# A change to a kernel

A Trainium2 kernel in Tile for eight cores. Each change is traced through the code before it is run; then its result is given, and at the end why.

## The inputs

From the reference program:

~~~python
D_MODEL = 2048
BATCH = 1
SEQ = 256
DEPTH = 2
N_MIXERS = 2
N_POOL_LAYERS = (DEPTH + 1) // 2
N_ATTN_LAYERS = DEPTH // 2
POOL_WINDOWS = (2, 4, 8, 16)
N_POOL_GROUPS = len(POOL_WINDOWS)
POOL_GROUP = D_MODEL // N_POOL_GROUPS
DIFF_HEAD_DIM = 128
N_DIFF_HEADS = D_MODEL // (2 * DIFF_HEAD_DIM)
V_HEAD_DIM = 2 * DIFF_HEAD_DIM
Q_BLOCK = 128
D_FF = int(math.ceil((8 * D_MODEL / 3) / 256) * 256)
RMS_EPS = 1e-6
kernel_name = "hybrid_pool_diffattn_alibi_swiglu"
_drawn_inputs = setup_float32
def setup_float32(seed: int = 0) -> dict:
    key = jax.random.key(0)
    ks = jax.random.split(key, 20)
    f32 = jnp.float32
    D = D_MODEL
    def nrm(k, shape, fan_in):
        return jax.random.normal(k, shape, f32) * (fan_in ** -0.5)
    def gain(k, shape):
        return 1.0 + 0.02 * jax.random.normal(k, shape, f32)
    return {
        "x": jax.random.normal(ks[0], (BATCH, SEQ, D), f32),
        "norm_mix": gain(ks[1], (DEPTH, D)),
        "norm_ffn": gain(ks[2], (DEPTH, D)),
        "pool_w": nrm(ks[3], (N_POOL_LAYERS, N_POOL_GROUPS, POOL_GROUP, POOL_GROUP), POOL_GROUP),
        "pool_scale": gain(ks[4], (N_POOL_LAYERS, D)),
        "w_qkv": nrm(ks[5], (N_ATTN_LAYERS, D, 3 * D), D),
        "lambda_q1": 0.1 * jax.random.normal(ks[6], (N_ATTN_LAYERS, DIFF_HEAD_DIM), f32),
        "lambda_k1": 0.1 * jax.random.normal(ks[7], (N_ATTN_LAYERS, DIFF_HEAD_DIM), f32),
        "lambda_q2": 0.1 * jax.random.normal(ks[8], (N_ATTN_LAYERS, DIFF_HEAD_DIM), f32),
        "lambda_k2": 0.1 * jax.random.normal(ks[9], (N_ATTN_LAYERS, DIFF_HEAD_DIM), f32),
        "subln_g": gain(ks[10], (N_ATTN_LAYERS, V_HEAD_DIM)),
        "w_o": nrm(ks[11], (N_ATTN_LAYERS, D, D), D),
        "w_gate": nrm(ks[12], (DEPTH, D, D_FF), D),
        "w_up": nrm(ks[13], (DEPTH, D, D_FF), D),
        "w_down": nrm(ks[14], (DEPTH, D_FF, D), D_FF),
        "final_norm": gain(ks[15], (D,)),
    }
def setup_float32(seed=0):
    import zlib
    import numpy as np
    out = dict(_drawn_inputs(seed))
    spreads = {}
    factors = {'norm_ffn': 3.201,
     'pool_scale': 3.328,
     'lambda_k2': 2.774,
     'subln_g': 6.351,
     'final_norm': 2.749}
    for name, (base, spread) in spreads.items():
        noise = np.random.default_rng([zlib.crc32(name.encode()), seed]).standard_normal(out[name].shape)
        drawn = base * np.exp(spread * noise) if base else spread * noise
        out[name] = __import__('jax').numpy.asarray(drawn.astype(out[name].dtype))
    for name, factor in factors.items():
        out[name] = (out[name] * factor).astype(out[name].dtype)
    return out
def setup_inputs():
    return {k: jnp.asarray(v).astype(jnp.bfloat16) for k, v in setup_float32(0).items()}
~~~

## The kernel

This version passes the check below.

~~~python
import math
from contextlib import ExitStack
import ml_dtypes
import numpy as np
import concourse.bass as bass
from concourse import mybir
BF = mybir.dt.bfloat16
F32 = mybir.dt.float32
ALU = mybir.AluOpType
ACTF = mybir.ActivationFunctionType
AX = mybir.AxisListType
ET = mybir.EngineType
D = 2048
S = 256
DFF = 5632
FS = DFF // 8
NK = D // 128
EPS = 1e-6
WINDOWS = (2, 4, 8, 16)
LAMBDA_INIT = 0.8 - 0.6 * math.exp(-0.3 * 1)
NEG = -1.0e30
def input_shard_spec():
    ax = ("core_a", "core_b", "hbm")
    pair = ("core_a", "core_b")
    return {
        "x": (None, None, pair),
        "norm_mix": (None, pair),
        "norm_ffn": (None, ax),
        "pool_w": (None, pair, None, "hbm"),
        "pool_scale": (None, ax),
        "w_o": (None, None, ax),
        "w_gate": (None, None, ax),
        "w_up": (None, None, ax),
        "w_down": (None, None, ax),
        "final_norm": (ax,),
    }
def _tables():
    bf = ml_dtypes.bfloat16
    pool = np.zeros((8, 128, 2, S), np.float32)
    for c in range(8):
        w = WINDOWS[c // 2]
        a = np.zeros((S, S), np.float32)
        for t in range(S):
            lo = max(0, t - w + 1)
            a[t, lo : t + 1] = 1.0 / min(t + 1, w)
        a -= np.eye(S, dtype=np.float32)
        pool[c] = a.T.reshape(2, 128, S).transpose(1, 0, 2)
    bias = np.zeros((8, 2, 2, S), np.float32)
    for c in range(8):
        sl = 2.0 ** (-(c + 1))
        pos = np.arange(S, dtype=np.float32)
        bias[c, 0, 0] = -sl * pos
        bias[c, 1, 0] = 1.0
        bias[c, 0, 1] = 1.0
        bias[c, 1, 1] = sl * pos
    cst = np.zeros((128, 256), np.float32)
    cst[:, :128] = np.eye(128)
    cst[:, 128:] = np.where(np.arange(128)[None, :] > np.arange(128)[:, None], NEG, 0.0)
    return pool.astype(bf), bias.astype(bf), cst.astype(bf)
UP = (5, 0, 1, 2, 3, 4)
DOWN = (0, 1, 2, 5, 3, 4)
def kernel(tc, ins, outs):
    nc = tc.nc
    pool_np, bias_np, cst_np = _tables()
    pool_tab = nc.inline_tensor(pool_np, name="pool_tab")
    bias_tab = nc.inline_tensor(bias_np, name="bias_tab")
    cst_tab = nc.inline_tensor(cst_np, name="cst_tab")
    x = ins["x"]
    out = outs[0]
    groups = [list(range(8))]
    pid = nc.sync.partition_id()
    pid_pe = nc.tensor.partition_id()
    pid_dve = nc.vector.partition_id()
    with (
        tc.sbuf_pool(name="wp", bufs=1) as wp,
        tc.sbuf_pool(name="ap", bufs=1) as apool,
        tc.sbuf_pool(name="tp", bufs=2) as tp,
        tc.psum_pool(name="pp", bufs=8) as pp,
        tc.manual_schedule(),
        ExitStack() as stack,
    ):
        def bank(dtype=F32):
            return pp.tile([128, 512 if dtype == F32 else 1024], dtype, tag="bank", name="bank")
        def at(shape, dtype, name, tag=None):
            return apool.tile(shape, dtype, name=name, tag=tag or name)
        def bfv(ap):
            return ap.bitcast(BF)
        xt = at([128, 2, 512], BF, "xt")
        xg = [xt[:, b, :] for b in range(2)]
        pw = at([128, 4, 256], BF, "pw")
        pt = at([128, 2, S], BF, "pt")
        cst = at([128, 256], BF, "cst")
        v0 = at([4, 128], BF, "v0")
        v1 = at([6, 128], BF, "v1")
        v2 = at([8, 128], BF, "v2")
        fg = at([1, 256], BF, "fg")
        brow = at([128, 2, S], BF, "brow")
        nc.scalar.dma_start(out=cst[:], in_=cst_tab[:, :])
        nc.sync.dma_start(out=xt[:], in_=x[0, :, :].rearrange("(b p) f -> p b f", p=128))
        nc.sync.dma_start(out=v0[:], in_=ins["norm_mix"][0, :].rearrange("(a p) -> a p", p=128))
        nc.sync.dma_start(out=pw[:], in_=ins["pool_w"][0, 0, :, :].rearrange("(a p) f -> p a f", p=128))
        evA = [at([128, 8, 128], F32, f"evA{j}") for j in range(2)]
        evB = [at([128, 8, 128], F32, f"evB{j}") for j in range(2)]
        evO = [at([128, 8, 128], F32, f"evO{b}") for b in range(2)]
        evs = [at([128, 8, 2], F32, f"evs{i}") for i in range(6)]
        ag = [at([128, 8, 128], F32, f"ag{i}") for i in range(6)]
        cc = stack.enter_context(
            tc.collective(
                replica_groups=groups, shared_outs=[t[:] for t in (*evA, *evB, *evO, *evs, *ag)], sems=31
            )
        )
        sems = list(cc.sems)
        nc.gpsimd.dma_start(out=v1[0:4, :], in_=ins["norm_ffn"].rearrange("l (a p) -> (l a) p", p=128))
        nc.gpsimd.dma_start(out=v1[4:6, :], in_=ins["pool_scale"][0, :].rearrange("(a p) -> a p", p=128))
        def gather(dst, src):
            s = sems.pop(0)
            inc = cc.remote_dma_broadcast_einops(dst, src, remote_sem=s, repeat="R p f -> S p R f")
            cc.wait_inc(s, inc, acquire=[dst])
        ident = cst[:, 0:128]
        cmask = cst[:, 128:256]
        wsrc = at([128, 512], BF, "wsrc")
        nc.vector.memset(wsrc[:], 0.0)
        dummy = at([128, 1], F32, "dummy")
        nc.vector.memset(dummy[:], 1.0)
        nc.scalar.activation(dummy[:], dummy[:], ACTF.Abs_reciprocal_sqrt)
        ones32 = at([128, 128], F32, "ones32")
        nc.vector.memset(ones32[:], 1.0)
        nc.vector.memset(brow[:], 0.0)
        epsc = at([128, 1], F32, "epsc")
        nc.vector.memset(epsc[:], EPS)
        onesb = at([128, 128], BF, "onesb")
        nc.vector.memset(onesb[:], 1.0)
        mhalf = at([128, 2], F32, "mhalf")
        nc.vector.memset(mhalf[:], -0.5)
        a5 = [at([128, 128], BF, f"a5_{b}") for b in range(2)]
        for b in range(2):
            nc.vector.memset(a5[b][:], 0.0)
        tail_off = nc.vector.snap((pid_dve % 2) * 64)
        ident32 = at([128, 128], F32, "ident32")
        def warm(n):
            pk = bank()
            for _ in range(n):
                nc.tensor.matmul(pk[:], wsrc[:, 0:128], wsrc[:], start=True, stop=True)
        warm(5)
        WINDOW = 5
        stream = []
        pending = []
        def sync_on(d, earlier, reason):
            tc.add_manual_dep(
                d.ins,
                earlier.ins.name,
                mybir.DependencyInfo(mybir.DependencyClass.Sync, mybir.DependencyReason.DATA),
                reason=reason,
            )
        def pump(n=None, after=None, window=WINDOW):
            for _ in range(len(pending) if n is None else n):
                d = pending.pop(0)()
                if after is not None:
                    sync_on(d, after, "weight loads leave room for an exchange")
                    after = None
                if len(stream) >= window:
                    sync_on(d, stream[-window], "bounded number of weight loads in flight")
                stream.append(d)
        def wload(get):
            def go():
                o, i = get()
                return nc.sync.dma_start(out=o, in_=i)
            pending.append(go)
        gu = [{}, {}]
        def plan_gu(l):
            for j in range(2):
                for r0 in range(0, 8, 2):
                    for i in range(2):
                        for h, nm in enumerate(("w_gate", "w_up")):
                            def get(j=j, r0=r0, i=i, h=h, nm=nm):
                                if i == 0 and h == 0:
                                    t = wp.tile([128, 2, 2, FS], BF, tag=f"gu_{j}_{r0}", name=f"gu{l}_{j}_{r0}")
                                    gu[l][(r0, j)] = t[:, 0, :, :]
                                    gu[l][(r0 + 1, j)] = t[:, 1, :, :]
                                src = ins[nm][l, :, :].rearrange("(r j p) f -> j p r f", j=2, p=128)
                                return gu[l][(r0 + i, j)][:, h, :], src[j, :, r0 + i, :]
                            wload(get)
        wd = [{}, {}]
        def plan_wd(l):
            w = ins["w_down"][l, :, :]
            for i in DOWN:
                for h in range(2):
                    def get(i=i, h=h):
                        if h == 0:
                            wd[l][i] = wp.tile([128, 8 if i < 5 else 4, 256], BF, tag=f"wd{i}", name=f"wd{l}_{i}")
                        t = wd[l][i]
                        if i < 5:
                            src = w.rearrange("(r f) c -> f r c", r=8)
                            return t[:, h * 4 : h * 4 + 4, :], src[i * 128 : i * 128 + 128, h * 4 : h * 4 + 4, :]
                        src = w.rearrange("(c two f) d -> two f c d", two=2, f=FS)
                        return t[h * 64 : h * 64 + 64, :, :], src[h, 640:704, :, :]
                    wload(get)
        wq = {}
        def plan_wq():
            for j in range(2):
                for r0 in range(0, 8, 2):
                    for h in range(3):
                        def get(j=j, r0=r0, h=h):
                            if h == 0:
                                t = wp.tile([128, 2, 3, 256], BF, name=f"wq_{j}_{r0}")
                                wq[r0, j, 0] = t
                                wq[(r0, j)] = t[:, 0, :, :]
                                wq[(r0 + 1, j)] = t[:, 1, :, :]
                            t = wq[r0, j, 0]
                            src = ins["w_qkv"][0, :, :].rearrange("(r j p) f -> j p r f", j=2, p=128)
                            return t[:, :, h, :], src[j, :, r0 : r0 + 2, bass.ds(pid * 256 + h * D, 256)]
                        wload(get)
        wo = {}
        def plan_wo():
            for q in range(4):
                def get(q=q):
                    if q == 0:
                        wo[0] = wp.tile([128, 8, 2, 256], BF, name="wo")
                    src = ins["w_o"][0, :, :].rearrange("(r e p) c -> p r e c", r=8, e=2)
                    return wo[0][:, 2 * q : 2 * q + 2, :, :], src[:, 2 * q : 2 * q + 2, :, :]
                wload(get)
        plan_gu(0)
        plan_wd(0)
        plan_wq()
        plan_wo()
        plan_gu(1)
        plan_wd(1)
        pump(3)
        nc.sync.dma_start(out=pt[:], in_=pool_tab[bass.ds(pid, 1), :, :, :].rearrange("o p b t -> p (o b) t"))
        pump(7)
        def rsqrt_mean(dst, ssq, n, name):
            tmp = tp.tile([128, 2], F32, tag="rs_tmp", name=name)
            w = ssq.shape[-1]
            nc.vector.tensor_scalar(tmp[:, :w], ssq, 1.0 / n, EPS, op0=ALU.mult, op1=ALU.add)
            nc.gpsimd.tensor_tensor(dst, tmp[:, :w], mhalf[:, :w], ALU.pow)
        obase = nc.tensor.snap((pid_pe % 2) * 256)
        pays = tp.tile([128, 2], F32, tag="pays", name="pays")
        j1 = tp.tile([128, 512], BF, tag="sq1", name="j1")
        nc.vector.scalar_tensor_tensor(
            j1[:], xg[0], 1.0, xg[0], ALU.mult, ALU.mult, accum_out=pays[:, 0:1]
        )
        j2 = tp.tile([128, 512], BF, tag="sq2", name="j2")
        nc.scalar.activation(j2[:], xg[1], ACTF.Square, accum_out=pays[:, 1:2])
        gather(evs[5][:], pays[:])
        xgT = at([128, 4, S], BF, "xgT")
        xoT = at([128, 2, S], F32, "xoT")
        hTg = at([128, 2, S], F32, "hTg")
        hT = at([128, 2, S], F32, "hT")
        gm = at([128, 4], F32, "gm")
        gv = at([128, 6], F32, "gv")
        sg0 = at([128, 2], F32, "sg0")
        g_ffn0, g_ffn1, p_scale = gv[:, 0:2], gv[:, 2:4], gv[:, 4:6]
        pxg = [bank(BF), bank(BF)]
        pv0 = bank(BF)
        pxo = bank(BF)
        pz = [bank(), bank()]
        pv = bank(BF)
        for b in range(2):
            for ct in range(4):
                nc.tensor.transpose(
                    pxg[b][:, ct * 128 : ct * 128 + 128], xg[b][:, ct * 128 : ct * 128 + 128], ident
                )
        nc.tensor.transpose(pv0[:, 0:4], v0[:], ident[:4, :4])
        for b in range(2):
            for oc in range(2):
                nc.tensor.transpose(
                    pxo[:, oc * 256 + b * 128 : oc * 256 + b * 128 + 128],
                    xg[b][:, bass.ds(obase + oc * 128, 128)],
                    ident,
                )
        nc.tensor.transpose(pv[:, 0:6], v1[:], ident[:6, :6])
        warm(1)
        nc.vector.tensor_copy(gm[:], pv0[:, 0:4])
        nc.vector.tensor_copy(gv[:], pv[:, 0:6])
        for oc in range(2):
            nc.scalar.activation(
                hTg[:, oc, :], pxo[:, oc * 256 : oc * 256 + 256], ACTF.Copy, scale=g_ffn0[:, oc : oc + 1]
            )
        for b in range(2):
            nc.vector.tensor_tensor(
                xgT[:, :, b * 128 : b * 128 + 128],
                pxg[b][:, 0:512].rearrange("p (c t) -> p c t", c=4),
                gm[:].unsqueeze(2).to_broadcast([128, 4, 128]),
                ALU.mult,
            )
        ssx = at([128, 2], F32, "ssx")
        rx = at([128, 2], F32, "rx")
        nc.vector.tensor_reduce(ssx[:], evs[5][:].rearrange("p r b -> p b r"), AX.X, ALU.add)
        nc.vector.tensor_tensor(sg0[:], p_scale, g_ffn0, ALU.mult)
        nc.scalar.activation(rx[:], ssx[:], ACTF.Abs_reciprocal_sqrt, bias=epsc[:], scale=0.5 / D)
        zr = at([128, 2, 256], BF, "zr")
        for b in range(2):
            for ct in range(4):
                nc.tensor.matmul(
                    pz[b][:, 0:256],
                    xgT[:, ct, b * 128 : b * 128 + 128],
                    pw[:, ct, :],
                    start=(ct == 0),
                    stop=(ct == 3),
                )
        nc.vector.tensor_scalar(zr[:, 0, :], pz[0][:, 0:256], rx[:, 0:1], None, op0=ALU.mult)
        nc.scalar.activation(zr[:, 1, :], pz[1][:, 0:256], ACTF.Copy, scale=rx[:, 1:2])
        nc.scalar.copy(xoT[:].rearrange("p a t -> p (a t)"), pxo[:, 0:512])
        nc.scalar.activation(dummy[:], dummy[:], ACTF.Silu)
        py = [bank(), bank()]
        for oc in range(2):
            for kt in range(2):
                nc.tensor.matmul(
                    py[oc][:, 0:S], zr[:, kt, oc * 128 : oc * 128 + 128], pt[:, kt, :], start=(kt == 0), stop=(kt == 1)
                )
        def send_h(j, acc, g, ev):
            pay = tp.tile([128, 128], F32, tag=f"pay{j}", name=f"pay{j}")
            d = nc.vector.scalar_tensor_tensor(
                bfv(pay[:]), acc, g[:, j : j + 1], hTg[:, j, :], ALU.mult, ALU.add
            )
            gather(ev[j][:], pay[:])
            return d
        sent = [send_h(oc, py[oc][:, 0:S], sg0, evA) for oc in range(2)]
        pump(6, after=sent[0])
        nc.sync.dma_start(
            out=v2[6:8, :], in_=ins["norm_mix"][1, bass.ds((pid % 2) * 256, 256)].rearrange("(a p) -> a p", p=128)
        )
        nc.sync.dma_start(out=brow[0:2, :, :], in_=bias_tab[bass.ds(pid, 1), :, :, :].rearrange("o a b t -> a (o b) t"))
        pump(16 + 12)
        for oc in range(2):
            nc.vector.scalar_tensor_tensor(
                hT[:, oc, :], py[oc][:, 0:S], p_scale[:, oc : oc + 1], xoT[:, oc, :], ALU.mult, ALU.add
            )
        nc.gpsimd.dma_start(out=v2[0:2, :], in_=ins["subln_g"][0, :].rearrange("(a p) -> a p", p=128))
        for i, n in enumerate(("lambda_q1", "lambda_k1", "lambda_q2", "lambda_k2")):
            nc.gpsimd.dma_start(out=v2[2 + i : 3 + i, :], in_=ins[n][0:1, :])
        nc.gpsimd.dma_start(out=fg[:], in_=ins["final_norm"].rearrange("(o f) -> o f", o=1))
        def squares():
            sqt = tp.tile([128, 2, S], BF, tag="sqt", name="sqt")
            for j in range(2):
                nc.scalar.activation(sqt[:, j, :], hT[:, j, :], ACTF.Square)
            return sqt
        def send_ssq(sqt, dst):
            ps = bank()
            for b in range(2):
                for j in range(2):
                    nc.tensor.matmul(
                        ps[:, b : b + 1],
                        sqt[:, j, b * 128 : b * 128 + 128],
                        onesb[:, 0:1],
                        start=(j == 0),
                        stop=(j == 1),
                    )
            pays = tp.tile([128, 2], F32, tag="pays", name="pays")
            nc.vector.tensor_copy(pays[:], ps[:, 0:2])
            gather(dst[:], pays[:])
        def token_scales(es, name):
            ss = tp.tile([128, 2], F32, tag="ss", name=name + "ss")
            nc.vector.tensor_reduce(ss[:], es[:].rearrange("p r b -> p b r"), AX.X, ALU.add)
            rc = at([128, 2], F32, name + "rc")
            rsqrt_mean(rc[:], ss[:], D, name + "t")
            dg = tp.tile([128, 2, 128], F32, tag="dg", name=name + "dg")
            for b in range(2):
                nc.vector.tensor_scalar(dg[:, b, :], ident32[:], rc[:, b : b + 1], None, op0=ALU.mult)
            return rc, dg
        def rbc_matmul(dg):
            pb = bank()
            for b in range(2):
                nc.tensor.matmul(pb[:, b * 128 : b * 128 + 128], ones32[:], dg[:, b, :], start=True, stop=True)
            return pb
        def residual_gain(g):
            for j in range(2):
                nc.vector.tensor_scalar(hTg[:, j, :], hT[:, j, :], g[:, j : j + 1], None, op0=ALU.mult)
        agt = at([128, 4, S], BF, "agt")
        def ffn_up(l, ev, es, sqt, mid, pre):
            banks = {i: bank() for i in UP}
            w = gu[l]
            def mm(i, kt, first, last):
                h = bfv(ev[kt[1]][:, kt[0], :])
                if i == 5:
                    for b in range(2):
                        nc.tensor.matmul(
                            banks[5][:, b * 128 : b * 128 + 128],
                            h[:, b * 128 : b * 128 + 128],
                            w[kt][:, :, 640:704],
                            start=(first and b == 0),
                            stop=(last and b == 1),
                        )
                else:
                    f = i * 128
                    nc.tensor.matmul(banks[i][:, 0:256], w[kt][:, 0, f : f + 128], h, start=first, stop=False)
                    nc.tensor.matmul(banks[i][:, 256:512], w[kt][:, 1, f : f + 128], h, start=False, stop=last)
            for r in range(8):
                for i in UP:
                    mm(i, (r, 0), r == 0, False)
                if r == 1:
                    send_ssq(sqt, es)
                if r == 5:
                    mid()
            rc, dg = token_scales(es, f"f{l}")
            rb = at([128, S], F32, "rb")
            for r in range(pre):
                for i in UP:
                    mm(i, (r, 1), False, False)
            for n, i in enumerate(UP):
                for r in range(pre, 8):
                    mm(i, (r, 1), False, r == 7)
                if n == 0:
                    pb = rbc_matmul(dg)
                    for b in range(2):
                        sg = tp.tile([128, 64], BF, tag="sgt", name="sgt")
                        nc.scalar.activation(
                            sg[:], banks[5][:, b * 128 : b * 128 + 64], ACTF.Silu, scale=rc[:, b : b + 1]
                        )
                        nc.vector.scalar_tensor_tensor(
                            a5[b][:, bass.ds(tail_off, 64)],
                            banks[5][:, b * 128 + 64 : b * 128 + 128],
                            rc[:, b : b + 1],
                            sg[:],
                            ALU.mult,
                            ALU.mult,
                        )
                    nc.scalar.copy(rb[:], pb[:, 0:S])
                    continue
                if n == 2:
                    p5 = bank(BF)
                    for b in range(2):
                        nc.tensor.transpose(p5[:, b * 128 : b * 128 + 128], a5[b][:], ident)
                    pay5 = tp.tile([128, 128], F32, tag="pay5", name="pay5")
                    nc.vector.tensor_copy(bfv(pay5[:]), p5[:, 0:S])
                    gather(ag[5][:], pay5[:])
                t = tp.tile([128, 2, S], BF, tag="gu", name="gu")
                nc.vector.tensor_tensor(
                    t[:],
                    banks[i][:].rearrange("p (a t) -> p a t", a=2),
                    rb[:].unsqueeze(1).to_broadcast([128, 2, S]),
                    ALU.mult,
                )
                sg = tp.tile([128, S], BF, tag="sg", name="sg")
                nc.scalar.activation(sg[:], t[:, 0, :], ACTF.Silu)
                paya = tp.tile([128, 128], F32, tag=f"paya{i}", name="paya")
                made = nc.vector.tensor_tensor(bfv(paya[:]), sg[:], t[:, 1, :], ALU.mult)
                gather(ag[i][:], paya[:])
            a = bfv(ag[5][:, :, :]).rearrange("p (c two) t -> p two c t", two=2)
            nc.vector.tensor_tensor(agt[:], a[:, 0, :, :], a[:, 1, :, :], ALU.add)
            return made
        DK = [
            (i, r) for i in DOWN for r in range(8 if i < 5 else 4)
        ]
        def a_k(k):
            return agt[:, k[1], :] if k[0] == 5 else bfv(ag[k[0]][:, k[1], :])
        def finish(j, acc, g, ev):
            d = send_h(j, acc, g, ev)
            nc.vector.tensor_tensor(hT[:, j, :], hT[:, j, :], acc, ALU.add)
            return d
        def attend(aT, vt, b):
            po = bank()
            for eh in range(2):
                for kb in range(b + 1):
                    nc.tensor.matmul(
                        po[:, eh * 128 : eh * 128 + 128],
                        vt[:, kb, eh * 128 : eh * 128 + 128],
                        aT[:, kb * 128 : kb * 128 + 128],
                        start=(kb == 0),
                        stop=(kb == b),
                    )
            return po
        def head_norm(b, po, sq, gs):
            pss = bank()
            for eh in range(2):
                nc.tensor.matmul(
                    pss[:, 0:128], onesb[:], sq[:, eh * 128 : eh * 128 + 128], start=(eh == 0), stop=(eh == 1)
                )
            ro = tp.tile([128, 128], F32, tag="ro", name="ro")
            nc.scalar.activation(ro[:], pss[:, 0:128], ACTF.Abs_reciprocal_sqrt, bias=epsc[:], scale=1.0 / 256)
            payo = tp.tile([128, 128], F32, tag="payo", name="payo")
            for eh in range(2):
                d = nc.vector.scalar_tensor_tensor(
                    bfv(payo[:, eh * 64 : eh * 64 + 64]),
                    po[:, eh * 128 : eh * 128 + 128],
                    gs[:, eh : eh + 1],
                    ro[:],
                    ALU.mult,
                    ALU.mult,
                )
            gather(evO[b][:], payo[:])
            return d
        sqt = squares()
        nc.vector.tensor_copy(ident32[:], ident)
        lam = {}
        def mid0():
            pv2 = bank(BF)
            nc.tensor.transpose(pv2[:, 0:8], v2[:], ident[:8, :8])
            gv2 = at([128, 8], F32, "gv2")
            nc.vector.tensor_copy(gv2[:], pv2[:, 0:8])
            gs = at([128, 2], F32, "gs")
            nc.vector.tensor_scalar(gs[:], gv2[:, 0:2], 1.0 - LAMBDA_INIT, None, op0=ALU.mult)
            lp = at([128, 2], F32, "lp")
            nc.vector.tensor_tensor(lp[:], gv2[:, 2:6:2], gv2[:, 3:7:2], ALU.mult)
            lam.update(g_mix1=gv2[:, 6:8], gs=gs, lp=lp)
            residual_gain(lam["g_mix1"])
        made = ffn_up(0, evA, evs[0], sqt, mid0, 3)
        pump(24 + 4, after=made)
        pl = bank()
        nc.tensor.matmul(pl[:, 0:2], ones32[:], lam["lp"][:], start=True, stop=True)
        le = at([128, 2], F32, "le")
        nc.scalar.activation(le[:], pl[:, 0:2], ACTF.Exp)
        nlam = at([128, 1], F32, "nlam")
        nc.vector.tensor_tensor(nlam[:], le[:, 1:2], le[:, 0:1], ALU.subtract)
        nc.vector.tensor_scalar(nlam[:], nlam[:], -LAMBDA_INIT, None, op0=ALU.add)
        gs = lam["gs"]
        accs = [bank(), bank()]
        def down0(j, pieces):
            for k in DK:
                if k[0] in pieces:
                    nc.tensor.matmul(
                        accs[j][:, 0:S],
                        wd[0][k[0]][:, k[1], j * 128 : j * 128 + 128],
                        a_k(k),
                        start=(k == DK[0]),
                        stop=(k == DK[-1]),
                    )
        down0(0, DOWN[:4])
        down0(1, DOWN[:2])
        down0(0, DOWN[4:])
        finish(0, accs[0][:, 0:S], lam["g_mix1"], evB)
        down0(1, DOWN[2:])
        finish(1, accs[1][:, 0:S], lam["g_mix1"], evB)
        residual_gain(g_ffn1)
        sqt = squares()
        pump(22)
        qb = [bank(), bank(), bank()]
        def qk_mm(c, kt, first, last):
            h = bfv(evB[kt[1]][:, kt[0], :])
            nc.tensor.matmul(qb[c][:, 0:256], wq[kt][:, 0, c * 128 : c * 128 + 128], h, start=first, stop=False)
            nc.tensor.matmul(qb[c][:, 256:512], wq[kt][:, 1, c * 128 : c * 128 + 128], h, start=False, stop=last)
        def v_mm(kt, first, last):
            h = bfv(evB[kt[1]][:, kt[0], :])
            for b in range(2):
                nc.tensor.matmul(
                    qb[2][:, b * 256 : b * 256 + 256],
                    h[:, b * 128 : b * 128 + 128],
                    wq[kt][:, 2, :],
                    start=(first and b == 0),
                    stop=(last and b == 1),
                )
        for r in range(8):
            qk_mm(0, (r, 0), r == 0, False)
            qk_mm(1, (r, 0), r == 0, False)
            v_mm((r, 0), r == 0, False)
            if r == 2:
                send_ssq(sqt, evs[1])
        rcq, dgq = token_scales(evs[1], "q")
        qk = at([128, 2, 2, S], BF, "qk", tag="xgT")
        rbq = at([128, 2, S], F32, "rbq", tag="xoT")
        for c in range(2):
            for r in range(8):
                qk_mm(c, (r, 1), False, r == 7)
            if c == 0:
                pb = rbc_matmul(dgq)
                nc.scalar.activation(rbq[:, 0, :], pb[:, 0:S], ACTF.Copy, scale=128.0**-0.5)
                nc.vector.tensor_copy(rbq[:, 1, :], pb[:, 0:S])
            nc.vector.tensor_tensor(qk[:, c, :, :], qb[c][:].rearrange("p (a t) -> p a t", a=2), rbq[:], ALU.mult)
        for r in range(8):
            v_mm((r, 1), False, r == 7)
        vt = at([128, 2, 256], BF, "vt")
        nc.vector.tensor_scalar(vt[:, 0, :], qb[2][:, 0:256], rcq[:, 0:1], None, op0=ALU.mult)
        nc.scalar.activation(vt[:, 1, :], qb[2][:, 256:512], ACTF.Copy, scale=rcq[:, 1:2])
        sb = [bank(), bank()]
        for b in range(2):
            n = 128 * (b + 1)
            for c in range(2):
                dst = sb[b][:, c * 256 : c * 256 + n]
                qs = slice(b * 128, b * 128 + 128)
                nc.tensor.matmul(dst, qk[:, c, 0, qs], qk[:, c, 1, 0:n], start=(c == 0), stop=False)
                nc.tensor.matmul(dst, brow[:, 0, qs], brow[:, 1, 0:n], start=False, stop=False)
                nc.tensor.matmul(sb[b][:, c * 256 + n - 128 : c * 256 + n], ident, cmask, start=False, stop=(c == 1))
        probs = []
        for b in range(2):
            n = 128 * (b + 1)
            sv = sb[b][:].rearrange("p (c k) -> p c k", c=2)[:, :, 0:n]
            nm = tp.tile([128, 2], F32, tag="nm", name="nm")
            nc.vector.tensor_reduce(nm[:], sv, AX.X, ALU.max, negate=True)
            e = tp.tile([128, 2, S], BF, tag="e", name="e")
            rs = tp.tile([128, 2], F32, tag="rs", name="rs")
            for c in range(2):
                nc.scalar.activation(
                    e[:, c, 0:n], sv[:, c, :], ACTF.Exp, bias=nm[:, c : c + 1], accum_out=rs[:, c : c + 1]
                )
            probs.append((e, rs))
        nc.scalar.activation(dummy[:], dummy[:], ACTF.Abs_reciprocal_sqrt)
        pa = [bank(BF), bank(BF)]
        aT = [tp.tile([128, S], BF, tag="aT", name="aT") for _ in range(2)]
        def mix_probs(b):
            n = 128 * (b + 1)
            e, rs = probs[b]
            ri = tp.tile([128, 2], F32, tag="ri", name="ri")
            nc.vector.reciprocal(ri[:], rs[:])
            rl = tp.tile([128, 1], F32, tag="rl", name="rl")
            nc.vector.tensor_tensor(rl[:], ri[:, 1:2], nlam[:], ALU.mult)
            t = tp.tile([128, S], BF, tag="et", name="et")
            nc.vector.tensor_scalar(t[:, 0:n], e[:, 1, 0:n], rl[:], None, op0=ALU.mult)
            a = tp.tile([128, S], BF, tag="a", name="a")
            nc.vector.scalar_tensor_tensor(a[:, 0:n], e[:, 0, 0:n], ri[:, 0:1], t[:, 0:n], ALU.mult, ALU.add)
            for kb in range(b + 1):
                nc.tensor.transpose(pa[b][:, kb * 128 : kb * 128 + 128], a[:, kb * 128 : kb * 128 + 128], ident)
        sq = [tp.tile([128, 256], BF, tag="jo", name="jo") for _ in range(2)]
        mix_probs(0)
        nc.vector.tensor_copy(aT[0][:, 0:128], pa[0][:, 0:128])
        pos = [attend(aT[0], vt, 0)]
        mix_probs(1)
        nc.scalar.activation(sq[0][:], pos[0][:, 0:256], ACTF.Square)
        nc.vector.tensor_copy(aT[1][:], pa[1][:, 0:256])
        pos.append(attend(aT[1], vt, 1))
        head_norm(0, pos[0], sq[0], gs)
        nc.scalar.activation(sq[1][:], pos[1][:, 0:256], ACTF.Square)
        head_norm(1, pos[1], sq[1], gs)
        nc.scalar.activation(dummy[:], dummy[:], ACTF.Silu)
        warm(5)
        po = [bank(), bank()]
        for b in range(2):
            ob = bfv(evO[b][:, :, :]).rearrange("p r (e t) -> p r e t", e=2)
            for j in range(2):
                for k in range(16):
                    nc.tensor.matmul(
                        po[j][:, b * 128 : b * 128 + 128],
                        wo[0][:, k // 2, k % 2, j * 128 : j * 128 + 128],
                        ob[:, k // 2, k % 2, :],
                        start=(k == 0),
                        stop=(k == 15),
                    )
                if b == 1:
                    sent = finish(j, po[j][:, 0:S], g_ffn1, evA)
        warm(6)
        pump(after=sent)
        sqt = squares()
        gf = at([128, 256], F32, "gf")
        hR = at([128, 2, 256], F32, "hR")
        fg32 = at([1, 256], F32, "fg32")
        def mid1():
            nc.vector.tensor_copy(fg32[:], fg[:])
            pf = bank()
            nc.tensor.matmul(pf[:, 0:256], ones32[0:1, :], fg32[:], start=True, stop=True)
            nc.scalar.copy(gf[:], pf[:, 0:256])
            for b in range(2):
                ph = bank()
                for oc in range(2):
                    nc.tensor.transpose(
                        ph[:, oc * 128 : oc * 128 + 128], hT[:, oc, b * 128 : b * 128 + 128], ident32[:]
                    )
                nc.scalar.copy(hR[:, b, :], ph[:, 0:256])
        ffn_up(1, evA, evs[2], sqt, mid1, 0)
        nc.scalar.activation(dummy[:], dummy[:], ACTF.Abs_reciprocal_sqrt)
        for b in range(2):
            evf = evB[b][:].rearrange("p r f -> p (r f)").rearrange("p (c r f) -> p c r f", c=2, r=8)
            pss = tp.tile([128, 2], F32, tag="pays", name="pss")
            for c in range(2):
                acc = bank()
                for n, k in enumerate(DK):
                    nc.tensor.matmul(
                        acc[:, 0:128],
                        a_k(k)[:, b * 128 : b * 128 + 128],
                        wd[1][k[0]][:, k[1], c * 128 : c * 128 + 128],
                        start=(n == 0),
                        stop=(n == len(DK) - 1),
                    )
                h4 = tp.tile([128, 128], F32, tag=f"h4{c}", name="h4")
                nc.vector.tensor_tensor(h4[:], hR[:, b, c * 128 : c * 128 + 128], acc[:, 0:128], ALU.add)
                jq = tp.tile([128, 128], BF, tag="jq", name="jq")
                nc.scalar.activation(jq[:], h4[:], ACTF.Square, accum_out=pss[:, c : c + 1])
                payf = tp.tile([128, 64], F32, tag=f"payf{c}", name="payf")
                nc.vector.tensor_tensor(bfv(payf[:]), h4[:], gf[:, c * 128 : c * 128 + 128], ALU.mult)
                if c == 0:
                    gather(evf[:, 0, :, :], payf[:])
            gather(evf[:, 1, :, :], payf[:])
            gather(evs[3 + b][:], pss[:])
            ss = tp.tile([128, 1], F32, tag="ssf", name="ssf")
            nc.vector.tensor_reduce(ss[:], evs[3 + b][:], AX.XY, ALU.add)
            rf = tp.tile([128, 1], F32, tag="rf", name="rf")
            nc.scalar.activation(rf[:], ss[:], ACTF.Abs_reciprocal_sqrt, bias=epsc[:], scale=1.0 / D)
            src = bfv(evB[b][:].rearrange("p r f -> p (r f)")).rearrange("p (c r f) -> p r c f", c=2, r=8)
            ot = bfv(evA[b][:, :, :])
            dst = ot.rearrange("p r (c f) -> p r c f", c=2)
            for lo, hi in ((0, 3), (3, 6), (6, 8)):
                if lo < 6:
                    nc.vector.tensor_scalar(dst[:, lo:hi], src[:, lo:hi], rf[:], None, op0=ALU.mult)
                else:
                    nc.scalar.activation(dst[:, lo:hi], src[:, lo:hi], ACTF.Copy, scale=rf[:])
                (nc.sync if lo < 6 else nc.scalar).dma_start(
                    out=out[0, b * 128 : b * 128 + 128, lo * 256 : hi * 256],
                    in_=ot[:, lo:hi, :].rearrange("p r f -> p (r f)"),
                )
~~~

## The check

Each version is built for the chip and then run in the instruction-level simulator with its race detector on. The run must end, and the outputs must be finite and agree with the reference within bounds. A version can fail by a data race, a semaphore race, a deadlock, NaN or inf, wrong values, a read of memory that it has not written, or a refusal by the build. The simulator fills memory that was never written with NaN and refuses most reads of bytes that still belong to an earlier tile. Tile gives a tile its slot at its first write; tiles of one tag take their slots in the order in which the code first writes them, while other ready work may be reordered; a deadlock over slots is found when the kernel is built.

## Change 1, to the kernel above

~~~diff
--- before.py
+++ after.py
@@ -141,7 +141,7 @@
             pk = bank()
             for _ in range(n):
                 nc.tensor.matmul(pk[:], wsrc[:, 0:128], wsrc[:], start=True, stop=True)
-        warm(5)
+        warm(6)
         WINDOW = 5
         stream = []
         pending = []
@@ -268,14 +268,8 @@
                     xg[b][:, bass.ds(obase + oc * 128, 128)],
                     ident,
                 )
-        nc.tensor.transpose(pv[:, 0:6], v1[:], ident[:6, :6])
         warm(1)
         nc.vector.tensor_copy(gm[:], pv0[:, 0:4])
-        nc.vector.tensor_copy(gv[:], pv[:, 0:6])
-        for oc in range(2):
-            nc.scalar.activation(
-                hTg[:, oc, :], pxo[:, oc * 256 : oc * 256 + 256], ACTF.Copy, scale=g_ffn0[:, oc : oc + 1]
-            )
         for b in range(2):
             nc.vector.tensor_tensor(
                 xgT[:, :, b * 128 : b * 128 + 128],
@@ -286,7 +280,6 @@
         ssx = at([128, 2], F32, "ssx")
         rx = at([128, 2], F32, "rx")
         nc.vector.tensor_reduce(ssx[:], evs[5][:].rearrange("p r b -> p b r"), AX.X, ALU.add)
-        nc.vector.tensor_tensor(sg0[:], p_scale, g_ffn0, ALU.mult)
         nc.scalar.activation(rx[:], ssx[:], ACTF.Abs_reciprocal_sqrt, bias=epsc[:], scale=0.5 / D)
         zr = at([128, 2, 256], BF, "zr")
         for b in range(2):
@@ -298,8 +291,14 @@
                     start=(ct == 0),
                     stop=(ct == 3),
                 )
+            if b == 0:
+                nc.tensor.transpose(pv[:, 0:6], v1[:], ident[:6, :6])
+        nc.vector.tensor_copy(gv[:], pv[:, 0:6])
+        nc.vector.tensor_tensor(sg0[:], p_scale, g_ffn0, ALU.mult)
+        nc.scalar.activation(hTg[:, 0, :], pxo[:, 0:256], ACTF.Copy, scale=g_ffn0[:, 0:1])
         nc.vector.tensor_scalar(zr[:, 0, :], pz[0][:, 0:256], rx[:, 0:1], None, op0=ALU.mult)
         nc.scalar.activation(zr[:, 1, :], pz[1][:, 0:256], ACTF.Copy, scale=rx[:, 1:2])
+        nc.scalar.activation(hTg[:, 1, :], pxo[:, 256:512], ACTF.Copy, scale=g_ffn0[:, 1:2])
         nc.scalar.copy(xoT[:].rearrange("p a t -> p (a t)"), pxo[:, 0:512])
         nc.scalar.activation(dummy[:], dummy[:], ACTF.Silu)
         py = [bank(), bank()]
@@ -649,31 +648,39 @@
         for b in range(2):
             evf = evB[b][:].rearrange("p r f -> p (r f)").rearrange("p (c r f) -> p c r f", c=2, r=8)
             pss = tp.tile([128, 2], F32, tag="pays", name="pss")
-            for c in range(2):
+            halves = 1 if b == 0 else 2
+            w = 256 // halves
+            for c in range(halves):
+                cs = slice(c * w, c * w + w)
                 acc = bank()
                 for n, k in enumerate(DK):
                     nc.tensor.matmul(
-                        acc[:, 0:128],
+                        acc[:, 0:w],
                         a_k(k)[:, b * 128 : b * 128 + 128],
-                        wd[1][k[0]][:, k[1], c * 128 : c * 128 + 128],
+                        wd[1][k[0]][:, k[1], cs],
                         start=(n == 0),
                         stop=(n == len(DK) - 1),
                     )
-                h4 = tp.tile([128, 128], F32, tag=f"h4{c}", name="h4")
-                nc.vector.tensor_tensor(h4[:], hR[:, b, c * 128 : c * 128 + 128], acc[:, 0:128], ALU.add)
-                jq = tp.tile([128, 128], BF, tag="jq", name="jq")
-                nc.scalar.activation(jq[:], h4[:], ACTF.Square, accum_out=pss[:, c : c + 1])
-                payf = tp.tile([128, 64], F32, tag=f"payf{c}", name="payf")
-                nc.vector.tensor_tensor(bfv(payf[:]), h4[:], gf[:, c * 128 : c * 128 + 128], ALU.mult)
-                if c == 0:
-                    gather(evf[:, 0, :, :], payf[:])
-            gather(evf[:, 1, :, :], payf[:])
+                h4 = tp.tile([128, 256], F32, tag="h4", name="h4")
+                nc.vector.tensor_tensor(h4[:, 0:w], hR[:, b, cs], acc[:, 0:w], ALU.add)
+                jq = tp.tile([128, 256], BF, tag="jq", name="jq")
+                nc.scalar.activation(jq[:, 0:w], h4[:, 0:w], ACTF.Square, accum_out=pss[:, c : c + 1])
+                payf = tp.tile([128, 128], F32, tag="payf", name="payf")
+                nc.vector.tensor_tensor(bfv(payf[:, 0 : w // 2]), h4[:, 0:w], gf[:, cs], ALU.mult)
+                if halves == 1:
+                    nc.vector.memset(pss[:, 1:2], 0.0)
+                    gather(evB[b][:], payf[:])
+                else:
+                    gather(evf[:, c, :, :], payf[:, 0:64])
             gather(evs[3 + b][:], pss[:])
             ss = tp.tile([128, 1], F32, tag="ssf", name="ssf")
             nc.vector.tensor_reduce(ss[:], evs[3 + b][:], AX.XY, ALU.add)
             rf = tp.tile([128, 1], F32, tag="rf", name="rf")
             nc.scalar.activation(rf[:], ss[:], ACTF.Abs_reciprocal_sqrt, bias=epsc[:], scale=1.0 / D)
-            src = bfv(evB[b][:].rearrange("p r f -> p (r f)")).rearrange("p (c r f) -> p r c f", c=2, r=8)
+            if halves == 1:
+                src = bfv(evB[b][:, :, :]).rearrange("p r (c f) -> p r c f", c=2)
+            else:
+                src = bfv(evB[b][:].rearrange("p r f -> p (r f)")).rearrange("p (c r f) -> p r c f", c=2, r=8)
             ot = bfv(evA[b][:, :, :])
             dst = ot.rearrange("p r (c f) -> p r c f", c=2)
             for lo, hi in ((0, 3), (3, 6), (6, 8)):
~~~

### Trace

1. Hunks in order.
 - `warm(5)` becomes `warm(6)`: one more matmul into the first `pk` bank.
 - Removed from the prologue: the `pv` transpose of `v1`, the `gv` copy, the two-trip `hTg` loop and the `sg0` product.
 - Added: the `pv` transpose between the `pz[0]` and `pz[1]` groups; then `gv`, `sg0`, `hTg[:, 0]`; and `hTg[:, 1]` after `zr[:, 1]`.
 - Tail: `halves` is 1 for b=0 and 2 for b=1. `acc`, `h4`, `jq` and `payf` widen, tags `h4{c}`/`payf{c}` become `h4`/`payf`, b=0 sends one whole `evB[0]`, `pss[:, 1:2]` gets a memset, and `src` has two views.

2. Extra warm matmul. It reads `wsrc`, zeroed by the memset before `warm`, and every pass has start=True and stop=True, so nothing accumulates. `pk` has no reader. Closed.

3. Is anything read before its moved producer? `gv` is written by `tensor_copy(gv[:], pv[:, 0:6])` after the transpose. Its views are `g_ffn0`, `g_ffn1` and `p_scale`. First reads are now `sg0`, `hTg[:, 0, :]` and `hTg[:, 1, :]`, all after the copy. Between the old and new places stand `gm`, `xgT`, `ssx`, `rx` and the `pz` matmuls; none names `gv`, `sg0` or `hTg`. The readers of `sg0` and `hTg` are in `send_h`, after `py`. Both halves of `hTg` use their own gain: columns 0:256 of `pxo` with `0:1`, 256:512 with `1:2`, as the loop did. Values are unchanged.

4. Does the transpose disturb `pz` accumulation? On trip b=0, ct=3 closes `pz[0]`; then the transpose writes `pv`; then b=1, ct=0 opens `pz[1]` with start=True. These are three separate bank tiles. The Trainium skill's PSUM page says a transpose of 2-byte elements clears its bank's bits, but that clearing stays inside the bank written, and neither group lives in `pv`. Six bf16 columns are an even count from an aligned start, so the words pair cleanly.

5. Bank slots, tag `bank`, eight slots. First writes in order: `pk`, `pxg[0]`, `pxg[1]`, `pv0`, `pxo`, second `pk`, `pz[0]`, `pv`: eight. The ninth, `pz[1]`, needs one back; the first `pk` has only matmul accesses, earlier on the same queue. `py[0]` and `py[1]` need two more: the `pxg` banks are freed by the `xgT` products, which `pz` already waited for. The six `banks` of `ffn_up` then follow `pv0` (freed by `gm`), `pxo` (freed by the `xoT` copy), and so on. The question is whether a late reader of `pxo` or `pv` can wait for PE work standing behind a bank request.

6. Queue walk for that question. PE: `xgT` wait, `pz[0]`, `pv` transpose (needs `v1` and `cst` loads), `pz[1]`, `py`. DVE: `gm`, `xgT`, `ssx` (needs the `evs[5]` exchange, sent before), `gv`, `sg0`, `zr[:, 0]`. ACT: `rx`, `hTg[:, 0]`, `zr[:, 1]`, `hTg[:, 1]`, `xoT`. Each arrow points to an earlier entry: `zr[:, 1]` stands behind `hTg[:, 0]`, which needs `gv`, which needs the transpose, which needs only loads and earlier PE work. No cycle forms.

7. Bank conflicts: `pxo` is read by ACT alone after its transposes; `pv` by DVE; `pz[0]` by DVE and `pz[1]` by ACT. Live tiles hold distinct banks, so no pair of engines shares one unordered.

8. Tail, b=0: halves=1, w=256, c=0, cs=0:256. `acc[:, 0:256]` is 1024 bytes of a 2048-byte bank. The moving operand `wd[1][..][:, k[1], 0:256]` is the whole last dimension; stationary is 128 columns. First key (0,0) starts, last key (4,7) stops: 44 matmuls. `h4[:, 0:256]`, `hR[:, 0, 0:256]` and `gf[:, 0:256]` match. `bfv(payf[:, 0:128])` is 256 bf16. All widths agree.

9. Is `pss` fully written for b=0? The Square accumulates all 256 columns into `pss[:, 0:1]`; the memset fills `pss[:, 1:2]`, both before `gather(evs[3][:], pss[:])`. The reduction with `AX.XY` over [8,2] then adds zeros. The sum is the same.

10. Layout for b=0. `gather(evB[0][:], payf[:])` places [128,128] F32 per rank into [128,8,128]. As bf16, each rank holds 256 columns in natural order, so `p r (c f) -> p r c f` with c=2 gives f=128, matching `dst`. b=1 keeps the (c r f) view: each `payf[:, 0:64]` lands in `evf[:, c]`, and `src` uses the old view. Each view matches its sender.

11. Tail, b=1: w=128, cs=0:128 then 128:256; `payf[:, 0:64]` is exactly the slice written. The source is now a slice of a 512-byte row with a contiguous 64-element inner run, partition from dim 0. No unwritten bytes are sent.

12. `payf` has two slots and three tiles: b0c0, b1c0, b1c1. The third waits for release of the first, whose exchange was issued well before and depends on nothing later. `pay0` likewise has three tiles (`evA`, `evB`, `evA`) in two slots, so a sent payload is released. `h4` reuse waits on DVE and ACT reads of the first only.

13. Semaphores: one for `evs[5]`, 2 `evA`, 7 in layer 0, 2 `evB`, 1 `evs[1]`, 2 `evO`, 2 `evA`, 7 in layer 1, then 2+3: 29 of `sems=31`. Each exchange pops its own.

14. Could a peer's write to `evB[0]` overtake local reads? Its last readers are the query/key/value matmuls; a peer reaches the tail only after receiving this core's `evO`, `evA` and `ag` payloads, which follow those reads.

15. Space per partition. `wp`: 45056+22528+24576+8192 = 100352. `ap`: about 77696 plus some 512 of small tiles = 78208. `tp`: 2×16288 = 32576. The sum is 211136 against roughly 212992 (208 KiB on the SBUF page). Growth: `h4` 0, `payf` 0, `jq` +512. It fits by about 1.8 KB on this count.

16. Weighing: no fault was met. The riskiest new access is the whole-buffer send into `evB[0]` with its own `src` view, closed by `src = bfv(evB[b][:, :, :]).rearrange("p r (c f) -> p r c f", c=2)`. The narrow space margin leaves a small doubt. The forecast is a pass.

Verdict before the run: it passes the check (chance of passing: 88 in 100).

### Result

The version passed the check.

## Why change 1 passed

A near version read memory that it had not written, or went out of bounds:

~~~text
concourse.bass_interp.WorkerFailure: Worker process crashed during simulation: 1 (exit code 1), 3 (exit code 1), 4 (exit code 1), 5 (exit code 1), 8 (exit code 1)
Worker 1 raised RuntimeError: Attempt to read data for psum tensor bank_210 (id: 8) accessed memory that's uninitialized
(The other workers' errors are in this exception's `raised`, and on stderr.)
~~~

From that version to this one:

~~~diff
--- before.py
+++ after.py
@@ -282,7 +282,4 @@
         nc.vector.tensor_reduce(ssx[:], evs[5][:].rearrange("p r b -> p b r"), AX.X, ALU.add)
         nc.scalar.activation(rx[:], ssx[:], ACTF.Abs_reciprocal_sqrt, bias=epsc[:], scale=0.5 / D)
-        nc.vector.tensor_copy(gv[:], pv[:, 0:6])
-        nc.vector.tensor_tensor(sg0[:], p_scale, g_ffn0, ALU.mult)
-        nc.scalar.activation(hTg[:, 0, :], pxo[:, 0:256], ACTF.Copy, scale=g_ffn0[:, 0:1])
         zr = at([128, 2, 256], BF, "zr")
         for b in range(2):
@@ -297,4 +294,7 @@
             if b == 0:
                 nc.tensor.transpose(pv[:, 0:6], v1[:], ident[:6, :6])
+        nc.vector.tensor_copy(gv[:], pv[:, 0:6])
+        nc.vector.tensor_tensor(sg0[:], p_scale, g_ffn0, ALU.mult)
+        nc.scalar.activation(hTg[:, 0, :], pxo[:, 0:256], ACTF.Copy, scale=g_ffn0[:, 0:1])
         nc.vector.tensor_scalar(zr[:, 0, :], pz[0][:, 0:256], rx[:, 0:1], None, op0=ALU.mult)
         nc.scalar.activation(zr[:, 1, :], pz[1][:, 0:256], ACTF.Copy, scale=rx[:, 1:2])
~~~

The easiest place to break is the moved chain that starts at `gv`. The bank `pv` has one writer, `nc.tensor.transpose(pv[:, 0:6], v1[:], ident[:6, :6])`, which this change puts under `if b == 0:` inside the `pz` loop. The line that keeps it right is `nc.vector.tensor_copy(gv[:], pv[:, 0:6])` standing after that loop, with `sg0` and both `hTg` halves after it. Tile takes a read-after-write dependency from the order in which the code traces accesses, so the copy waits for the transpose.

The near version had the copy, `sg0` and `hTg[:, 0, :]` before `zr = at(...)`, ahead of the loop. No write of `pv` had been traced then, so no wait could order the copy behind the transpose, which came later in the code. The message reports an uninitialised read of `psum tensor bank_210`; it does not name the instruction, but the lines that differ move only this chain, whose PSUM reads are of `pv` and `pxo`; the transposes that write `pxo` stand above in both versions, so the tensor is `pv`.

The deciding rule, that a read needs a write traced before it, comes from the code's order and the message. In the kernel before the change the transpose stood ahead of `warm(1)` and the copy after it. What a chip would return for the early read was not run.

The trace in hindsight. The forecast was right. Step 3 decided it: it places the `gv` copy after the transpose and every first read of `gv`, `sg0` and `hTg` after the copy. Recounted and agreeing: 44 matmuls per accumulator, 29 semaphores of 31, and 100352 + 78208 + 32576 = 211136 bytes. Step 12 leaned partly on `pay0`, because the release of a sent payload is not in the printed lines; the pass settles for the simulator that three `payf` tiles run through two slots. It likewise settles the narrow space margin of step 15 and the two `evB` layouts of steps 10 and 11.

To carry over. When a PSUM producer is moved into a later loop, check that each consumer, here the `gv` copy and the values made from it, is also written after that producer, because a read traced earlier gets no wait on it.
